# A change to a kernel

A Trainium2 kernel in raw Bass. Each change is traced through the code before it is run; then its result is given, and at the end why.

## The inputs

From the reference program:

~~~python
D_MODEL = 1024
BATCH = 1
SEQ = 1024
DEPTH = 1
CTX_LEN = 256
GRID_W = 64
N_MOD = 9
EPS = 1e-6
D_FF = 2816
ATTN_HEADS = 8
ATTN_KV_HEADS = 2
HEAD_DIM = 64
ROPE_AXIS_DIM = HEAD_DIM // 2
ROPE_THETA = 10000.0
BLOCK_Q = 128
GLA_HEADS = 4
GLA_DK = 64
GLA_DV = 128
GLA_RANK = 16
GLA_GATE_NORM = 16.0
GLA_CHUNK = 64
ATTN_Q_W = ATTN_HEADS * HEAD_DIM
ATTN_KV_W = ATTN_KV_HEADS * HEAD_DIM
GLA_K_W = GLA_HEADS * GLA_DK
GLA_V_W = GLA_HEADS * GLA_DV
N_BRANCH = 2
IN_SIZES = (ATTN_Q_W, ATTN_KV_W, ATTN_KV_W, GLA_K_W, GLA_K_W, GLA_V_W, GLA_V_W, 2 * GLA_RANK, N_BRANCH * D_MODEL)
IN_SPLITS = tuple(int(v) for v in np.cumsum(IN_SIZES)[:-1])
IN_WIDTH = int(sum(IN_SIZES))
kernel_name = "hybrid_gqa_gla_macaron_dit_layer"
_drawn_inputs = setup_inputs
def setup_inputs(seed: int = 0) -> dict:
    key = jax.random.key(seed)
    ks = jax.random.split(key, 19)
    def nrm(k, shape, scale):
        return jax.random.normal(k, shape, jnp.float32) * scale
    D = D_MODEL
    return {
        "x": nrm(ks[0], (BATCH, SEQ, D), 1.0),
        "c": nrm(ks[1], (BATCH, D), 1.0),
        "ctx": nrm(ks[2], (BATCH, CTX_LEN, D), 1.0),
        "c_ctx": nrm(ks[3], (D,), 1.0),
        "w_mod": nrm(ks[4], (DEPTH, D, N_MOD * D), 0.5 * D ** -0.5),
        "b_mod": nrm(ks[5], (DEPTH, N_MOD * D), 0.02),
        "g_norm": 1.0 + nrm(ks[6], (DEPTH, 3, D), 0.02),
        "w_ffn_up": nrm(ks[7], (DEPTH, 2, D, 2 * D_FF), D ** -0.5),
        "w_ffn_down": nrm(ks[8], (DEPTH, 2, D_FF, D), D_FF ** -0.5),
        "w_in": nrm(ks[9], (DEPTH, D, IN_WIDTH), D ** -0.5),
        "g_q": 1.0 + nrm(ks[10], (DEPTH, HEAD_DIM), 0.02),
        "g_k": 1.0 + nrm(ks[11], (DEPTH, HEAD_DIM), 0.02),
        "w_decay": nrm(ks[12], (DEPTH, 2, GLA_RANK, GLA_K_W), GLA_RANK ** -0.5),
        "b_decay": nrm(ks[13], (DEPTH, 2, GLA_K_W), 0.1),
        "g_gla": 1.0 + nrm(ks[14], (DEPTH, GLA_DV), 0.02),
        "w_branch": nrm(ks[15], (DEPTH, N_BRANCH, ATTN_Q_W, D), ATTN_Q_W ** -0.5),
        "b_gate": nrm(ks[16], (DEPTH, N_BRANCH * D), 0.1),
        "w_out": nrm(ks[17], (DEPTH, D, D), D ** -0.5),
        "g_final": 1.0 + nrm(ks[18], (D,), 0.02),
    }
def setup_inputs(seed=0):
    import zlib
    import numpy as np
    out = dict(_drawn_inputs(seed))
    spreads = {}
    factors = {'ctx': 5.422,
     'c_ctx': 4.585,
     'b_mod': 3.422,
     'g_norm': 8.0,
     'g_q': 8.0,
     'g_k': 8.0,
     'w_decay': 2.808,
     'b_decay': 8.0,
     'g_gla': 8.0,
     'b_gate': 8.0,
     'g_final': 2.904}
    for name, (base, spread) in spreads.items():
        noise = np.random.default_rng([zlib.crc32(name.encode()), seed]).standard_normal(out[name].shape)
        drawn = base * np.exp(spread * noise) if base else spread * noise
        out[name] = __import__('jax').numpy.asarray(drawn.astype(out[name].dtype))
    for name, factor in factors.items():
        out[name] = (out[name] * factor).astype(out[name].dtype)
    return out
~~~

## The kernel

This version passes the check below. Parts that the changes do not touch are left out, as marked.

~~~python
from contextlib import ExitStack
import concourse.bass as bass
from concourse import mybir
import numpy as np
F32 = mybir.dt.float32
F32R = mybir.dt.float32r
I32 = mybir.dt.int32
ALU = mybir.AluOpType
ACT = mybir.ActivationFunctionType
AX_X = mybir.AxisListType.X
P = 128
D = 1024
KT = D // P
SEQ = 1024
CTX = 256
TOK = SEQ + CTX
D_FF = 2816
EPS = 1e-6
HEADS, KV_HEADS, HD = 8, 2, 64
GLA_HEADS, DK, DV = 4, 64, 128
RANK = 16
GATE_NORM = 16.0
GRID_W = 64
ROPE_THETA = 10000.0
SCALE = HD ** -0.5
LAT = [(0, 512), (512, 512)]
ALL = LAT + [(1024, 256)]
C_Q, C_K, C_V = 0, 512, 640
C_GQ, C_GK, C_GV, C_GZ, C_LOW, C_GATE = 768, 1024, 1280, 1792, 2304, 2336
A_BMOD, A_GNORM, A_GFINAL, A_BGATE, A_C = 0, 72, 96, 104, 120
B_CCTX, B_BDEC, B_GGLA, B_GQ, B_GK = 0, 8, 12, 13, 14
B_ROWS = 15
N_LEVELS = 7
K_ID, K_ONES, K_BLK, K_PERM, K_MASK = 0, 1, 2, 3, 4
N_CONST = K_MASK + N_LEVELS
PANEL0 = 2
CHUNK = 128
N_CHUNKS = TOK // CHUNK
LAT_CHUNKS = SEQ // CHUNK
# ... lines 40 to 52 left out
def rope_tables():
    axis = HD // 2
    freqs = np.float32(ROPE_THETA) ** (-np.arange(0, axis, 2, dtype=np.float32) / np.float32(axis))
    t = np.arange(SEQ)
    row, col = (t // GRID_W).astype(np.float32), (t % GRID_W).astype(np.float32)
    ang = np.concatenate([row[:, None] * freqs, col[:, None] * freqs], axis=-1).astype(np.float32)
    d = np.arange(P)
    sign = np.where(d % HD < HD // 2, -1, 1).astype(np.float32)
    cos, sin = np.cos(ang).T, np.sin(ang).T
    return np.stack([cos[d % axis], sin[d % axis] * sign[:, None]]).astype(np.float32)
def build(nc, x, c, ctx_in, c_ctx, w_mod, b_mod, g_norm, w_ffn_up, w_ffn_down, w_in, g_q, g_k,
# ... lines 64 to 66 left out
    def at(name, kb, shape, dt=F32):
        return nc.alloc_sbuf_tensor_at(name, [P, *shape], dt, offset=base + int(kb * 1024))
    def sem(name):
        return stack.enter_context(nc.semaphore(name))
# ... lines 71 to 101 left out
    psum = stack.enter_context(nc.psum_tensor("psum", [P, 8 * 512], F32))
# ... lines 103 to 121 left out
    def split_panel(dve, p, n=1024):
        q, par = p
        dve.wait_ge(raw_loaded[par], 16 * q)
        dve.wait_ge(panel_used, 2 * q + par - 1)
        nc.vector.tensor_copy(wh[:, par, 0:n], raw[:, par, 0:n]).then_inc(panel_split, 1)
        dve.wait_ge(panel_split, 4 * q + 2 * par + 1)
        nc.vector.tensor_tensor(wl[:, par, 0:n], raw[:, par, 0:n], wh[:, par, 0:n].bitcast(F32),
                                ALU.subtract).then_inc(panel_split, 1)
    def pn(p):
        return (p // 2, p % 2)
    def load_panel(sp, p, dst, src):
        q, par = p
        sp.wait_ge(panel_split, 4 * q + 2 * par - 2)
        sp.dma_start(dst, src).then_inc(raw_loaded[par], 16)
    def wait_panel(pe, p):
        q, par = p
        pe.wait_ge(panel_split, 4 * q + 2 * par + 2)
    def three(pe, o, hi_w, lo_w, hi_x, lo_x, first, last):
        pe.matmul(o, hi_w, hi_x, start=first, stop=False)
        pe.matmul(o, hi_w, lo_x, start=False, stop=False)
        return pe.matmul(o, lo_w, hi_x, start=False, stop=last)
    MOD_BLOCKS = 9 * D // 512
    MOD_GROUP = MOD_BLOCKS // 3
    MOD_LATE = 4 * MOD_GROUP
    def mod_slot(p):
        return (mod_raw if p < MOD_LATE else mod_raw_late)[p % 3]
    def mod_load(sp, p):
        n, half = p // 2, p % 2
        if p >= 3:
            sp.wait_ge(mod_product, p - 2)
        src = w_mod[0].rearrange("(k p) n -> p k n", p=P)[:, 4 * half:4 * half + 4, n * 512:(n + 1) * 512]
        sp.dma_start(mod_slot(p)[:, :, :], src).then_inc(mod_loaded[p % 3], 16)
# ... lines 154 to 175 left out
    N_VEC_DMA = 12
# ... lines 177 to 196 left out
        def turn(n):
            pe.wait_ge(mod_copied, n + 1)
            for q in range(4):
                m = 4 * (n % MOD_GROUP) + q
                mm = pe.transpose(ps[3 + n // MOD_GROUP][:, 2 * m:2 * m + 2],
                                  mod_row[0:2, n % 2, q * P:(q + 1) * P], ident[0:2, 0:2])
            mm.then_inc(mod_turned, 1)
# ... lines 204 to 218 left out
    def mod_copy(dve, n):
        dve.wait_ge(mod_product, 2 * (n + 1))
        if n >= 2:
            dve.wait_ge(mod_turned, n - 1)
        nc.vector.tensor_copy(mod_row[0:2, n % 2, :], ps[6 + n % 2][0:2, :]).then_inc(mod_copied, 1)
# ... lines 224 to 236 left out
    def turn_evac(nc_copy, q, done):
        for i in range(TOK // P):
            u = 2 * i + q
            nc_copy(u, h0[:, 4 * q:4 * q + 4, i * P:(i + 1) * P],
                    ps[u % 6][:, :].rearrange("p (k t) -> p k t", k=4)).then_inc(done, 1)
    def load_act(act):
        act.wait_ge(cols_copied, 3)
        nc.scalar.activation(silu_c[:, :, 0], cols_a[:, A_C:A_C + 8], ACT.Silu).then_inc(silu_c_done, 1)
        nc.scalar.activation(silu_c[:, :, 1], cols_b[:, B_CCTX:B_CCTX + 8], ACT.Silu).then_inc(silu_c_done, 1)
        def copy(u, o, i):
            act.wait_ge(turned, u + 1)
            return nc.scalar.activation(o, i, ACT.Copy)
        turn_evac(copy, 1, turn_evac_s)
    def load_dve(dve):
        nc.vector.memset(eps, EPS).then_inc(cols_copied, 1)
        dve.wait_ge(cols_ready, 2)
        nc.vector.tensor_copy(cols_a[:, :], ps[7][:, 0:P]).then_inc(cols_copied, 1)
        nc.vector.tensor_copy(cols_b[:, 0:B_ROWS], ps[7][:, P:P + B_ROWS]).then_inc(cols_copied, 1)
        def copy(u, o, i):
            dve.wait_ge(turned, u + 1)
            return nc.vector.tensor_copy(o, i)
        turn_evac(copy, 0, turn_evac_v)
        dve.wait_ge(cols_copied, 3)
    class Norm:
# ... lines 261 to 264 left out
        def __init__(self, c0, i, h, hi, lo, chunks, final=None):
            self.i, self.h, self.hi, self.lo, self.chunks, self.final = i, h, hi, lo, chunks, final
            self.c0, self.u0 = c0, KT * c0
        def normed(self, eng, c):
            eng.wait_ge(self.lo_done, self.u0 + KT * (c + 1))
        def act(self, act, ready, early=False):
            C = len(self.chunks)
            def square(c, k):
                t0, w = self.chunks[c]
                u = c * KT + k
                ready(act, c, k)
                if u >= 2:
                    act.wait_ge(self.sq_used, self.u0 + u - 1)
                nc.scalar.activation(sq[:, u % 2, 0:w], self.h[:, k, t0:t0 + w], ACT.Square)\
                    .then_inc(self.sq_done, 1)
            def root(c):
                t0, w = self.chunks[c]
                if early:
                    act.wait_ge(self.total_done, c + 1)
                else:
                    act.wait_ge(self.sq_used, self.u0 + KT * (c + 1))
                nc.scalar.activation(rstd[:, t0:t0 + w], ps[c][:, 0:w], ACT.Sqrt, bias=eps, scale=1.0 / D)\
                    .then_inc(self.root_done, 1)
            def high(c, k):
                t0, w = self.chunks[c]
                s = 1 if t0 >= SEQ else 0
                u = c * KT + k
                act.wait_ge(self.scaled, self.u0 + u + 1)
                nc.scalar.activation(self.hi[:, k, t0:t0 + w], norm_t[:, u % 2, 0:w], ACT.Identity,
                                     bias=modv[:, 8 * 3 * self.i + k, s:s + 1]).then_inc(self.hi_done, 1)
# ... lines 295 to 310 left out
        def pe(self, pe):
            for c, (t0, w) in enumerate(self.chunks):
                for k in range(KT):
                    u = c * KT + k
                    pe.wait_ge(self.sq_done, self.u0 + u + 1)
                    pe.matmul(ps[c][:, 0:w], ones, sq[:, u % 2, 0:w], start=(k == 0), stop=(k == KT - 1))\
                        .then_inc(self.sq_used, 1)
# ... lines 318 to 331 left out
        def early_pe(self, pe, after):
            for c, (t0, w) in enumerate(self.chunks):
                pe.wait_ge(self.sq_used, KT * (c + 1))
                pe.matmul(ps[c][:, 0:w], ones, sq_sum[:, c % 2, 0:w], start=True, stop=True)\
                    .then_inc(self.total_done, 1)
                after(c)
        def inverse(self, dve, c):
            t0, w = self.chunks[c]
            dve.wait_ge(self.root_done, self.c0 + c + 1)
            nc.vector.reciprocal(rstd[:, t0:t0 + w], rstd[:, t0:t0 + w]).then_inc(self.rstd_done, 1)
        def dve(self, dve, after=lambda u: None, early=False):
# ... lines 343 to 345 left out
            def lo(u):
                c, k = divmod(u, KT)
                t0, w = self.chunks[c]
                s = 1 if t0 >= SEQ else 0
                dve.wait_ge(self.hi_done, self.u0 + u + 1)
                nc.vector.scalar_tensor_tensor(self.lo[:, k, t0:t0 + w], norm_t[:, u % 2, 0:w],
                                               modv[:, 8 * 3 * self.i + k, s:s + 1],
                                               self.hi[:, k, t0:t0 + w].bitcast(F32), ALU.add, ALU.subtract)\
                    .then_inc(self.lo_done, 1)
# ... lines 355 to 377 left out
    class Ffn:
        GROUPS = D_FF // 256
        def __init__(self, tag, f, gate_i, h, norm, hid_hi, hid_lo, chunks, panel0):
            self.f, self.gate_i, self.h, self.norm = f, gate_i, h, norm
            self.hh, self.hl, self.chunks, self.panel0 = hid_hi, hid_lo, chunks, panel0
            self.up_done = sem(f"up_done_{tag}")
            self.a_free = sem(f"a_free_{tag}")
            self.b_free = sem(f"b_free_{tag}")
            self.hid_done = sem(f"hid_done_{tag}")
            self.down_done = sem(f"down_done_{tag}")
            self.down_free = sem(f"down_free_{tag}")
            self.end_panel = panel0 + 6 * self.GROUPS
            self.down_banks = (6, 7, 5) if len(chunks) == 3 else (6, 7, 2, 5)
            self.n_down = len(self.down_banks)
        def run(self, eng, body):
            with eng.Fori(0, self.GROUPS - 1) as g:
                body(g, False)
            body(self.GROUPS - 1, True)
        def panel(self, g, j):
            return (3 * g + (self.panel0 + j) // 2, (self.panel0 + j) % 2)
        def slot(self, j):
            return (self.panel0 + j) % 2
        def sp(self, sp):
            up = w_ffn_up[0, self.f].rearrange("(k p) n -> p k n", p=P)
            down = w_ffn_down[0, self.f].rearrange("(k p) n -> p k n", p=P)
            def body(g, last):
                for j in range(4):
                    col = g * 256 + (j // 2) * P + (j % 2) * D_FF
                    load_panel(sp, self.panel(g, j), raw[:, self.slot(j), :].rearrange("p (k n) -> p k n", k=KT),
                               up[:, :, bass.ds(col, P)])
                for j in range(4, 6):
                    load_panel(sp, self.panel(g, j), raw[:, self.slot(j), :].rearrange("p (k n) -> p k n", k=2),
                               down[:, bass.ds(g * 2, 2), (j - 4) * 512:(j - 3) * 512])
            self.run(sp, body)
        def pe(self, pe):
            C = len(self.chunks)
# ... lines 414 to 445 left out
        def wait_up(self, eng, g, t, half, c):
            C = len(self.chunks)
            if c < C - 1:
                eng.wait_ge(self.up_done, g * (4 * (C - 1)) + ((2 * t + half) * (C - 1) + c + 1))
            else:
                eng.wait_ge(panel_used, g * 6 + (self.panel0 + 2 * t + half + 1))
        def act(self, act):
            C = len(self.chunks)
            act.sem_inc(self.a_free, C)
            def body(g, last):
                for t in range(2):
                    for c, (t0, w) in enumerate(self.chunks):
                        self.wait_up(act, g, t, 0, c)
                        act.wait_ge(self.b_free, g * (2 * C) + (t * C + c + 1))
                        nc.scalar.activation(silu_a[:, c, 0:w], ps[c][:, 0:w], ACT.Silu).then_inc(self.a_free, 1)
            self.run(act, body)
        def dve(self, dve):
            C = len(self.chunks)
# ... lines 464 to 505 left out
        def wait_end(self, eng):
            eng.wait_ge(self.down_free, self.n_down + 8 * len(self.chunks) * self.GROUPS)
    def result_pe(pe, ready):
        for i in range(SEQ // P):
            ready(pe, i)
            for q in range(2):
                u = 2 * i + q
                if u >= 6:
                    pe.wait_ge(fin_evac_s if q else fin_evac_v, (u - 6) // 2 + 1)
                for k in range(4):
                    mm = pe.transpose(ps[2 + u % 6][:, k * P:(k + 1) * P],
                                      y_fin[:, 4 * q + k, i * P:(i + 1) * P], ident)
                mm.then_inc(fin_turned, 1)
    def result_copy(eng, q, copy, done):
        for i in range(SEQ // P):
            u = 2 * i + q
            eng.wait_ge(fin_turned, u + 1)
            copy(y_rows[:, i, q * 512:(q + 1) * 512], ps[2 + u % 6][:, :]).then_inc(done, 1)
    def result_sp(sp):
        for i in range(SEQ // P):
            sp.wait_ge(fin_evac_v, i + 1)
            sp.wait_ge(fin_evac_s, i + 1)
            sp.dma_start(out[0, i * P:(i + 1) * P, :], y_rows[:, i, :]).then_inc(out_stored[i % 2], 16)
        for b in range(2):
            sp.wait_ge(out_stored[b], 16 * (SEQ // P // 2))
# ... lines 531 to 576 left out
    h_dram = nc.dram_tensor("h_saved", (P, KT, SEQ), F32, kind="Internal").ap()
    gate_dram = nc.dram_tensor("gates_saved", (20, P, SEQ), F32, kind="Internal").ap()
# ... lines 579 to 584 left out
    N_KEPT = len(win)
# ... lines 586 to 591 left out
    def win_sp(sp, panel0, ffn0, norm):
        w = w_in[0].rearrange("(k p) n -> p k n", p=P)
        for i, (col, width, _, _) in enumerate(win):
            p = panel0 + i
            load_panel(sp, pn(p), raw[:, p % 2, 0:KT * width].rearrange("p (k n) -> p k n", k=KT),
                       w[:, :, col:col + width])
            if i == 0:
                ffn0.wait_end(sp)
                sp.dma_start(h_dram, h0[:, :, 0:SEQ]).then_inc(h_saved, 16)
# ... lines 601 to 616 left out
    def win_act(act, panel0):
        act.wait_ge(h_saved, 16)
        inner, kept = 0, sum(len(ch) for _, _, ch, _ in win[:N_KEPT])
        for u, (i, c) in enumerate(win_units):
            _, m, chunks, target = win[i]
# ... lines 622 to 642 left out
    def win_dve(dve, panel0):
        for i, (_, width, _, _) in enumerate(win):
            if i >= 1:
                split_panel(dve, pn(panel0 + i), KT * width)
# ... lines 647 to 655 left out
    def gla_setup_sp(sp):
        sp.wait_ge(panel_split, 2 * merge_p0)
        mod_load(sp, MOD_LATE)
        mod_load(sp, MOD_LATE + 1)
        sp.wait_ge(dec_zero, 1)
        sp.dma_start(wdec[0:RANK, 0:256], w_decay[0, 0]).then_inc(dec_loaded, 16)
        sp.dma_start(wdec[RANK:2 * RANK, 256:512], w_decay[0, 1]).then_inc(dec_loaded, 16)
        for n in range(4):
            sp.wait_ge(saved[n], 16 * 10)
        for p in range(MOD_LATE + 2, 2 * MOD_BLOCKS):
            mod_load(sp, p)
# ... lines 667 to 689 left out
        def turn_keys(s):
            d, ch, _, _ = steps[s]
            if s >= 2:
                pe.wait_ge(g_kcopy, s - 1)
            for t in range(2):
                mm = pe.transpose(ps[s % 2][:, t * P:(t + 1) * P], kk[:, 2 * d + t, ch * P:(ch + 1) * P], ident)
            mm.then_inc(g_kt, 1)
# ... lines 697 to 765 left out
        def decayed_keys(j):
            dve.wait_ge(g_dexp, j + 1)
            nc.vector.tensor_tensor(kk[:, j, :], dexp[:, j % 2, :], gk_f[:, j % 2, :], ALU.mult).then_inc(g_kk, 1)
# ... lines 769 to 801 left out
    N_SCORES = N_LEVELS + 1
    def bank_of(par, cc):
        return 2 * (cc // 2) + par
# ... lines 805 to 856 left out
        def outputs(hf):
            dve.wait_ge(g_oz, hf + 1)
            for cp in range(2):
                for par in range(2):
                    src = ps[4 + 2 * cp + par][:, :].rearrange("p (c t i) -> p t c i", c=2, t=2)
                    dst = gla_o[:, par::2, hf * 512 + cp * 256:hf * 512 + cp * 256 + 256]\
                        .rearrange("p t (c i) -> p t c i", c=2)
                    nc.vector.tensor_copy(dst, src).then_inc(g_oc, 1)
# ... lines 865 to 876 left out
                def halves(a):
                    v = a.rearrange("p t (n r s) -> p t n r s", r=2, s=s)
                    return v[:, :, :, 0, :], v[:, :, :, 1, :]
# ... lines 880 to 890 left out
            def products(lv):
                g = hf * N_LEVELS + lv - 1
                dve.wait_ge(g_eq, 2 * g + 2)
                if lv >= 2 or hf > 0:
                    dve.wait_ge(g_sc, hf * N_SCORES + lv - 1)
                nc.vector.scalar_tensor_tensor(qcs[lv % 2][:, :, :], gq_f[:, :, tok], DK ** -0.5,
                                               eqs[lv % 2][:, :, :], ALU.mult, ALU.mult).then_inc(g_qk, 1)
                nc.vector.tensor_tensor(kcs[lv % 2][:, :, :], gk_f[:, :, tok], eks[lv % 2][:, :, :], ALU.mult)\
                    .then_inc(g_qk, 1)
            def take(lv):
                g = hf * N_SCORES + lv
                dve.wait_ge(g_sc, g + 1)
                for b in range(4):
                    par, cp = b % 2, b // 2
                    dst = scores[:, par, 2 * cp:2 * cp + 2, :, :].rearrange("p c t i -> p (c t) i")
                    src = ps[4 * (lv % 2) + b][:, :].rearrange("p (n i) -> p n i", i=P)
                    if lv == 0:
                        if hf > 0:
                            dve.wait_ge(g_oz, hf)
                        nc.vector.tensor_copy(dst, src).then_inc(g_pred, 1)
                    else:
                        dve.wait_ge(g_pred, 4 * g + b - 3)
                        m = cst[:, K_MASK + lv - 1:K_MASK + lv, :].bitcast(I32).to_broadcast([P, 4, P])
                        nc.vector.copy_predicated(dst, m, src).then_inc(g_pred, 1)
            differences(1)
            differences(2)
            if hf > 0:
                outputs(hf - 1)
            for d in range(2):
                dve.wait_ge(g_qde, 2 * hf + d + 1)
                nc.vector.scalar_tensor_tensor(qdec[:, d, :, :], gq_f[:, :, tok], DK ** -0.5, qdec[:, d, :, :],
                                               ALU.mult, ALU.mult).then_inc(g_qd, 1)
            for lv in range(N_SCORES):
                if lv + 1 < N_SCORES:
                    products(lv + 1)
                if lv + 3 < N_SCORES:
                    differences(lv + 3)
                take(lv)
        outputs(1)
    z_loaded, o_sq, o_ss, o_ln, o_rs, o_norm, o_gate, o_hi, o_lo = (
        sem(n) for n in ("z_loaded", "o_sq", "o_ss", "o_ln", "o_rs", "o_norm", "o_gate", "o_hi", "o_lo"))
    o_units = [(hd, c) for hd in range(GLA_HEADS) for c in range(2)]
    def gla_out_sp(sp):
        for n in range(4):
            sp.wait_ge(saved[n], 16 * 10)
        sp.wait_ge(g_oz, 2)
        sp.dma_start(gz_s[:, :, :], gate_dram[0:4].rearrange("n p t -> p n t")).then_inc(z_loaded, 16)
    def gla_out_act(act):
        def square(u):
            hd, c = o_units[u]
            if u >= 2:
                act.wait_ge(o_ss, u - 1)
            nc.scalar.activation(sq[:, u % 2, :], gla_o[:, hd, c * 512:(c + 1) * 512], ACT.Square).then_inc(o_sq, 1)
        act.wait_ge(g_oc, 8)
        square(0)
        for u in range(8):
            if u < 7:
                square(u + 1)
            act.wait_ge(o_ss, u + 1)
            nc.scalar.activation(gla_r[:, u, :], ps[u % 4][:, :], ACT.Ln, bias=eps, scale=1.0 / DV).then_inc(o_ln, 1)
        for half in range(2):
            act.wait_ge(o_ln, 4 * half + 4)
            r = gla_r[:, 4 * half:4 * half + 4, :]
            nc.scalar.activation(r, r, ACT.Exp, scale=-0.5).then_inc(o_rs, 1)
    def gla_out_pe(pe):
        for u in range(8):
            pe.wait_ge(o_sq, u + 1)
            if u >= 4:
                pe.wait_ge(o_ln, u - 3)
            pe.matmul(ps[u % 4][:, :], ones, sq[:, u % 2, :], start=True, stop=True).then_inc(o_ss, 1)
    def gla_out_dve(dve):
        dve.wait_ge(z_loaded, 16)
        for u, (hd, c) in enumerate(o_units):
            t = slice(c * 512, (c + 1) * 512)
            dve.wait_ge(o_rs, u // 4 + 1)
            nc.vector.scalar_tensor_tensor(gla_n[:, 0, :], gla_o[:, hd, t], cols_b[:, B_GGLA:B_GGLA + 1],
                                           gla_r[:, u, :], ALU.mult, ALU.mult).then_inc(o_norm, 1)
            dve.wait_ge(o_norm, u + 1)
            nc.vector.tensor_tensor(gla_n[:, 1, :], gla_n[:, 0, :], gz_s[:, hd, t], ALU.mult).then_inc(o_gate, 1)
            dve.wait_ge(o_gate, u + 1)
            nc.vector.tensor_copy(glah[:, hd, t], gla_n[:, 1, :]).then_inc(o_hi, 1)
            dve.wait_ge(o_hi, u + 1)
            nc.vector.tensor_tensor(glal[:, hd, t], gla_n[:, 1, :], glah[:, hd, t].bitcast(F32), ALU.subtract)\
                .then_inc(o_lo, 1)
    qk_units = [("k", 0, c) for c in range(3)] + [("q", t, c) for t in range(4) for c in range(2)]
    rotated_units = [u for u, (_, _, c) in enumerate(qk_units) if c < 2]
    qk_copies = [4 if kind == "k" else 2 for kind, _, _ in qk_units]
    qk_blocks = [(4 * c if kind == "k" else 10 + 8 * t + 4 * c, 4 * c if kind == "k" else 8 * t + 4 * c, ALL[c][1] // P)
                 for kind, t, c in qk_units]
    rope_loaded, k_sq, k_ss, k_root, k_inv, k_spread, k_r_done, k_norm, k_perm, k_a, k_b, k_rot, k_hi, k_lo = (
        sem(n) for n in ("rope_loaded", "k_sq", "k_ss", "k_root", "k_inv", "k_spread", "k_r_done", "k_norm", "k_perm", "k_a", "k_b",
                         "k_rot", "k_hi", "k_lo"))
    v_turned, v_hi, v_lo = sem("v_turned"), sem("v_hi"), sem("v_lo")
    def qk_src(unit):
        kind, t, c = unit
        t0, w = ALL[c]
        if kind == "k":
            return k_f[:, t0:t0 + w], t0, w
        return q_f[:, t, t0:t0 + w], t0, w
    def qk_sp(sp):
        sp.dma_start(rope_t[:, :, :], rope.rearrange("a p t -> p a t")).then_inc(rope_loaded, 16)
    def qk_act(act):
        def square(u):
            src, _, w = qk_src(qk_units[u])
            if u >= 2:
                act.wait_ge(k_ss, u - 1)
            nc.scalar.activation(qk_sq[:, u % 2, 0:w], src, ACT.Square).then_inc(k_sq, 1)
        for u in range(len(qk_units)):
            square(u)
        act.wait_ge(k_ss, len(qk_units))
        nc.scalar.activation(qk_c[:, :, :], ps[0][:, 0:84].rearrange("p (n h) -> p n h", h=2), ACT.Sqrt,
                             bias=eps, scale=1.0 / HD).then_inc(k_root, 1)
        act.wait_ge(k_inv, 1)
        for dst, n0, n in ((k_r[:, :, :], 0, 10), (q_r[:, 0:16, :], 10, 16), (q_r[:, 16:32, :], 26, 16)):
            nc.scalar.activation(dst.rearrange("p n (h d) -> p n h d", h=2),
                                 qk_c[:, n0:n0 + n, :].unsqueeze(3).to_broadcast([P, n, 2, HD]), ACT.Copy)\
                .then_inc(k_spread, 1)
        for u, (kind, t, c) in enumerate(qk_units):
            t0, w = ALL[c]
            act.wait_ge(k_rot, u + 1)
            for half in range(2):
                own = slice(HD * half, HD * half + HD)
                other = slice(HD * (1 - half), HD * (1 - half) + HD)
                r = rot[own, u % 2, 0:w]
                if kind == "q":
                    nc.scalar.activation(qs[own, 2 * t + half, t0:t0 + w], r, ACT.Copy).then_inc(k_hi, 1)
                else:
                    for o in (own, other):
                        nc.scalar.activation(kh[o, half, t0:t0 + w], r, ACT.Copy).then_inc(k_hi, 1)
    def qk_pe(pe):
        pe.wait_ge(o_ln, 8)
        for u, (n0, _, n) in enumerate(qk_blocks):
            pe.wait_ge(k_sq, u + 1)
            for b in range(n):
                mm = pe.matmul(ps[0][:, 2 * (n0 + b):2 * (n0 + b) + 2], qk_sq[:, u % 2, b * P:(b + 1) * P],
                               cst[:, K_BLK, ::HD], start=True, stop=True)
            mm.then_inc(k_ss, 1)
        for n in range(3):
            for b in range(4 if n < 2 else 2):
                kt = 4 * n + b
                mm = pe.transpose(ps[4 + n][:, b * P:(b + 1) * P], v_f[:, kt * P:(kt + 1) * P], ident)
            mm.then_inc(v_turned, 1)
        pe.wait_ge(v_lo, 3)
        def spread(u):
            kind, t, c = qk_units[u]
            _, n0, n = qk_blocks[u]
            pe.wait_ge(k_spread, 1 if kind == "k" else 2 + t // 2)
            if u - 4 in rotated_units:
                pe.wait_ge(k_norm, rotated_units.index(u - 4) + 1)
            elif u >= 4:
                pe.wait_ge(k_rot, u - 3)
            for b in range(n):
                w = (k_r if kind == "k" else q_r)[:, n0 + b, :]
                mm = pe.matmul(ps[u % 4][:, b * P:(b + 1) * P], w, ident, start=True, stop=True)
            mm.then_inc(k_r_done, 1)
        for u in range(4):
            spread(u)
        m = 0
        for u in range(len(qk_units)):
            if u in rotated_units:
                pe.wait_ge(k_norm, m + 1)
                if m >= 2:
                    pe.wait_ge(k_b, m - 1)
                pe.matmul(ps[6 + m % 2][:, :], cst[:, K_PERM, :], qn[:, m % 2, :], start=True, stop=True)\
                    .then_inc(k_perm, 1)
                m += 1
            if u + 4 < len(qk_units):
                spread(u + 4)
    def qk_dve(dve):
        dve.wait_ge(k_root, 1)
        nc.vector.reciprocal(qk_c[:, :, :], qk_c[:, :, :]).then_inc(k_inv, 1)
        dve.wait_ge(o_lo, 8)
        for n in range(3):
            m = 4 if n < 2 else 2
            src = ps[4 + n][:, 0:m * P].rearrange("p (b g d) -> p b g d", b=m, g=2)
            dve.wait_ge(v_turned, n + 1)
            nc.vector.tensor_copy(vv[:, 4 * n:4 * n + m, :, 0, :], src).then_inc(v_hi, 1)
            dve.wait_ge(v_hi, n + 1)
            nc.vector.tensor_tensor(vv[:, 4 * n:4 * n + m, :, 1, :], src,
                                    vv[:, 4 * n:4 * n + m, :, 0, :].bitcast(F32), ALU.subtract).then_inc(v_lo, 1)
        def low(u):
            kind, t, c = qk_units[u]
            t0, w = ALL[c]
            dve.wait_ge(k_hi, sum(qk_copies[:u + 1]))
            for half in range(2):
                own = slice(HD * half, HD * half + HD)
                other = slice(HD * (1 - half), HD * (1 - half) + HD)
                r = rot[own, u % 2, 0:w]
                if kind == "q":
                    hd = 2 * t + half
                    nc.vector.tensor_tensor(qs[other, hd, t0:t0 + w], r, qs[own, hd, t0:t0 + w].bitcast(F32),
                                            ALU.subtract).then_inc(k_lo, 1)
                else:
                    for o in (own, other):
                        nc.vector.tensor_tensor(kl[o, half, t0:t0 + w], r, kh[own, half, t0:t0 + w].bitcast(F32),
                                                ALU.subtract).then_inc(k_lo, 1)
        dve.wait_ge(rope_loaded, 16)
        def normed(u, dst, done):
            kind = qk_units[u][0]
            src, _, w = qk_src(qk_units[u])
            g = cols_b[:, (B_GK if kind == "k" else B_GQ):(B_GK if kind == "k" else B_GQ) + 1]
            dve.wait_ge(k_r_done, u + 1)
            nc.vector.scalar_tensor_tensor(dst, src, g, ps[u % 4][:, 0:w], ALU.mult, ALU.mult).then_inc(done, 1)
        def rotate(u):
            m = rotated_units.index(u)
            _, t0, w = qk_src(qk_units[u])
            dve.wait_ge(k_norm, m + 1)
            nc.vector.tensor_tensor(rot[:, u % 2, 0:w], qn[:, m % 2, 0:w], rope_t[:, 0, t0:t0 + w], ALU.mult)\
                .then_inc(k_a, 1)
            dve.wait_ge(k_perm, m + 1)
            nc.vector.tensor_tensor(rot_b[:, m % 2, 0:w], ps[6 + m % 2][:, 0:w], rope_t[:, 1, t0:t0 + w],
                                    ALU.mult).then_inc(k_b, 1)
            dve.wait_ge(k_a, m + 1)
            dve.wait_ge(k_b, m + 1)
            nc.vector.tensor_tensor(rot[:, u % 2, 0:w], rot[:, u % 2, 0:w], rot_b[:, m % 2, 0:w], ALU.add)\
                .then_inc(k_rot, 1)
        normed(0, qn[:, 0, :], k_norm)
        for u, (_, _, c) in enumerate(qk_units):
            if u + 1 in rotated_units:
                normed(u + 1, qn[:, rotated_units.index(u + 1) % 2, :], k_norm)
            if u >= 1:
                low(u - 1)
            if u in rotated_units:
                rotate(u)
            else:
                normed(u, rot[:, u % 2, 0:ALL[c][1]], k_rot)
        low(len(qk_units) - 1)
    N_K_LO = sum(qk_copies)
    s_lat, s_ctx, mx_done, nm_done, exp_lat, exp_ctx, rt_done, ri_done, dg_done = (
        sem(n) for n in ("s_lat", "s_ctx", "mx_done", "nm_done", "exp_lat", "exp_ctx", "rt_done", "ri_done", "dg_done"))
    t_done, p_hi, p_lo, pv_done = (sem(n) for n in ("t_done", "p_hi", "p_lo", "pv_done"))
    ot_done, os_done, a_hi, a_lo = (sem(n) for n in ("ot_done", "os_done", "a_hi", "a_lo"))
    Q_BLOCKS = SEQ // P
    N_STEP = HEADS * Q_BLOCKS
    N_PAIR = N_STEP // 2
    TGROUPS = [(0, 4), (4, 8), (8, 10)]
    TG = len(TGROUPS)
    K_TILES = TOK // P
    def latent_scores(i):
        return psum[:, SEQ * (i % 2):SEQ * (i % 2 + 1)]
    context_scores = ps[4][:, 0:CTX]
    def turned_of(i, r):
        a, b = TGROUPS[r]
        return ps[5 + (TG * i + r) % 2][:, 0:(b - a) * P]
    def att_pe(pe):
        pe.wait_ge(k_lo, N_K_LO)
        pe.wait_ge(v_lo, 3)
        def score(i, context):
            hd, qt = divmod(i, Q_BLOCKS)
            kv = hd // (HEADS // KV_HEADS)
            if context and i >= 1:
                pe.wait_ge(exp_ctx, i)
            if not context and i >= 2:
                pe.wait_ge(exp_lat, i - 1)
            for t0, w in ALL[2:] if context else LAT:
                o = context_scores if context else latent_scores(i)[:, t0:t0 + w]
                q = qs[:, hd, qt * P:(qt + 1) * P]
                pe.matmul(o, q, kh[:, kv, t0:t0 + w], start=True, stop=False)
                mm = pe.matmul(o, q, kl[:, kv, t0:t0 + w], start=False, stop=True)
            mm.then_inc(s_ctx if context else s_lat, 1)
        def turn(i, groups):
            pe.wait_ge(exp_lat, i + 1)
            pe.wait_ge(dg_done, i + 1)
            for r in groups:
                a, b = TGROUPS[r]
                n = TG * i + r
                if n >= 2:
                    pe.wait_ge(p_lo, n - 1)
                for kt in range(a, b):
                    mm = pe.matmul(turned_of(i, r)[:, (kt - a) * P:(kt - a + 1) * P],
                                   probs[i % 3][:, kt * P:(kt + 1) * P], diag[:, i % 2, :], start=True, stop=True)
                mm.then_inc(t_done, 1)
        def values(v, tiles):
            kv = 2 * v // Q_BLOCKS // (HEADS // KV_HEADS)
            pe.wait_ge(p_lo, 2 * TG * (v + 1))
            if v >= 1:
                pe.wait_ge(os_done, v)
            o = ps[7][:, 0:256]
            for kt in tiles:
                w = vv[:, kt, kv, :, :].rearrange("p a d -> p (a d)")
                pe.matmul(o, w, pth[:, v % 2, kt, :], start=(kt == 0), stop=False)
                mm = pe.matmul(o, w, ptl[:, v % 2, kt, :], start=False, stop=(kt == K_TILES - 1))
            if K_TILES - 1 in tiles:
                mm.then_inc(pv_done, 1)
        score(0, False)
        score(0, True)
        score(1, False)
        for i in range(N_STEP + 4):
            if 2 <= i < N_STEP + 2:
                turn(i - 2, (2,))
            if i + 1 < N_STEP:
                score(i + 1, True)
            if i >= 4:
                values((i - 4) // 2, range(5, K_TILES) if i % 2 else range(0, 5))
            if 1 <= i <= N_STEP:
                turn(i - 1, (0, 1))
            if i + 2 < N_STEP:
                score(i + 2, False)
    def att_act(act):
        def exp_context(i):
            act.wait_ge(nm_done, i + 1)
            if i >= 3:
                act.wait_ge(t_done, TG * (i - 2))
            nc.scalar.activation(probs[i % 3][:, SEQ:TOK], context_scores, ACT.Exp, bias=nmax[:, i:i + 1],
                                 scale=SCALE, accum_out=rs[:, i, 1:2]).then_inc(exp_ctx, 1)
        def exp_latent(i):
            nc.scalar.activation(probs[i % 3][:, 0:SEQ], latent_scores(i), ACT.Exp, bias=nmax[:, i:i + 1],
                                 scale=SCALE, accum_out=rs[:, i, 0:1]).then_inc(exp_lat, 1)
        def high(i, groups):
            v = i // 2
            if v >= 2:
                act.wait_ge(pv_done, v - 1)
            for r in groups:
                a, b = TGROUPS[r]
                act.wait_ge(t_done, TG * i + r + 1)
                nc.scalar.activation(pth[:, v % 2, a:b, (i % 2) * P:(i % 2 + 1) * P],
                                     turned_of(i, r).rearrange("p (k q) -> p k q", q=P), ACT.Copy).then_inc(p_hi, 1)
        def fold(v):
            act.wait_ge(pv_done, v + 1)
            if v >= 2:
                act.wait_ge(os_done, v - 1)
            nc.scalar.activation(att_t[0:HD, 0, v % 2, :], ps[7][HD:P, 0:256], ACT.Copy)\
                .then_inc(ot_done, 1)
        for i in range(N_STEP + 4):
            if i < N_STEP:
                exp_context(i)
            if 2 <= i < N_STEP + 2:
                high(i - 2, (2,))
            if i < N_STEP:
                exp_latent(i)
            if i >= 5 and i % 2 == 1:
                fold((i - 5) // 2)
            if 1 <= i <= N_STEP:
                high(i - 1, (0, 1))
    def att_dve(dve):
        def maxima(i):
            dve.wait_ge(s_lat, i + 1)
            nc.vector.reduce_max(mtot[:, i, 0:1], latent_scores(i), AX_X).then_inc(mx_done, 1)
            dve.wait_ge(s_ctx, i + 1)
            nc.vector.reduce_max(mtot[:, i, 1:2], context_scores, AX_X).then_inc(mx_done, 1)
        def bias(i):
            dve.wait_ge(mx_done, 2 * (i + 1))
            nc.vector.tensor_scalar(nmax[:, i:i + 1], mtot[:, i, 0:1], mtot[:, i, 1:2], -SCALE, ALU.max, ALU.mult)\
                .then_inc(nm_done, 1)
        def low(i, r):
            v = i // 2
            a, b = TGROUPS[r]
            q = slice((i % 2) * P, (i % 2 + 1) * P)
            dve.wait_ge(p_hi, TG * i + r + 1)
            nc.vector.tensor_tensor(ptl[:, v % 2, a:b, q], turned_of(i, r).rearrange("p (k q) -> p k q", q=P),
                                    pth[:, v % 2, a:b, q].bitcast(F32), ALU.subtract).then_inc(p_lo, 1)
        def total(i):
            dve.wait_ge(exp_ctx, i + 1)
            dve.wait_ge(exp_lat, i + 1)
            nc.vector.tensor_tensor(rtot[:, i:i + 1], rs[:, i, 0:1], rs[:, i, 1:2], ALU.add).then_inc(rt_done, 1)
        def inverse(i):
            dve.wait_ge(rt_done, i + 1)
            nc.vector.reciprocal(rinv[:, i:i + 1], rtot[:, i:i + 1]).then_inc(ri_done, 1)
        def diagonal(i):
            dve.wait_ge(ri_done, i + 1)
            if i >= 2:
                dve.wait_ge(t_done, TG * (i - 1))
            nc.vector.tensor_scalar(diag[:, i % 2, :], ident, rinv[:, i:i + 1], None, ALU.mult).then_inc(dg_done, 1)
        def finish(v, stage):
            hd, qb = divmod(v, Q_BLOCKS // 2)
            rows = slice(HD * (hd % 2), HD * (hd % 2) + HD)
            q = slice(qb * 256, (qb + 1) * 256)
            if stage == 0:
                dve.wait_ge(ot_done, v + 1)
                nc.vector.tensor_tensor(att_t[rows, 1, v % 2, :], ps[7][0:HD, 0:256],
                                        att_t[0:HD, 0, v % 2, :], ALU.add).then_inc(os_done, 1)
            elif stage == 1:
                dve.wait_ge(os_done, v + 1)
                nc.vector.tensor_copy(ah[rows, hd // 2, q], att_t[rows, 1, v % 2, :]).then_inc(a_hi, 1)
            else:
                dve.wait_ge(a_hi, v + 1)
                nc.vector.tensor_tensor(al[rows, hd // 2, q], att_t[rows, 1, v % 2, :],
                                        ah[rows, hd // 2, q].bitcast(F32), ALU.subtract).then_inc(a_lo, 1)
        for i in range(N_STEP + 5):
            before = 1 <= i <= N_STEP
            if i < N_STEP:
                maxima(i)
            if before:
                total(i - 1)
            if i < N_STEP:
                bias(i)
            if before:
                inverse(i - 1)
            for r in range(TG):
                if 2 <= i < N_STEP + 2:
                    low(i - 2, r)
                if r == 0 and before:
                    diagonal(i - 1)
                if i >= 6 and i % 2 == 0:
                    finish((i - 6) // 2, r)
    gate_loaded = [sem("gate_loaded0"), sem("gate_loaded1")]
    m_done, m_t1, m_t2, m_sum, m_hi, m_lo = (sem(n) for n in ("m_done", "m_t1", "m_t2", "m_sum", "m_hi", "m_lo"))
    w_done, w_res = sem("w_done"), sem("w_res")
    h_back = sem("h_back")
    def merge_sp(sp, panel0):
        wb = w_branch[0].rearrange("b (k p) n -> p (b k) n", p=P)
        sp.wait_ge(a_lo, N_PAIR)
        for n in range(KT):
            load_panel(sp, pn(panel0 + n), raw[:, (panel0 + n) % 2, :].rearrange("p (k n) -> p k n", k=KT),
                       wb[:, :, n * P:(n + 1) * P])
            if n >= 2:
                sp.wait_ge(m_t2, 2 * (n - 1))
            sp.dma_start(merge_gate[:, n % 2, :, :],
                         gate_dram[4:20].rearrange("(b n) p t -> p b n t", b=2)[:, :, n, :])\
                .then_inc(gate_loaded[n % 2], 16)
        wo = w_out[0].rearrange("(k p) n -> p k n", p=P)
        for n in range(KT):
            load_panel(sp, pn(panel0 + KT + n), raw[:, (panel0 + KT + n) % 2, :].rearrange("p (k n) -> p k n", k=KT),
                       wo[:, :, n * P:(n + 1) * P])
            if n == 0:
                sp.wait_ge(panel_used, panel0 + KT)
                sp.wait_ge(h_saved, 16)
                sp.dma_start(h1[:, :, :], h_dram).then_inc(h_back, 16)
    def merge_pe(pe, panel0):
        pe.wait_ge(a_lo, N_PAIR)
        for n in range(KT):
            p = panel0 + n
            wait_panel(pe, pn(p))
            for b, (hi, lo) in enumerate(((ah, al), (glah, glal))):
                for c, (t0, w) in enumerate(LAT):
                    u = 4 * n + 2 * b + c
                    if u >= 8:
# ... lines 1318 to 1384 left out
    def once(f):
        return lambda eng, c, k: f(eng) if (c, k) == (0, 0) else None
    block = stack.enter_context(nc.Block())
    @block.sync
    def _(sp):
        load_sp(sp)
        ffn0.sp(sp)
        win_sp(sp, win_p0, ffn0, norm1)
        gla_setup_sp(sp)
        gla_out_sp(sp)
        qk_sp(sp)
        merge_sp(sp, merge_p0)
        ffn1.sp(sp)
        result_sp(sp)
# ... lines 1399 to 1401 left out
        def ready0(act):
            act.wait_ge(turn_evac_v, 10)
            act.wait_ge(turn_evac_s, 10)
# ... lines 1405 to 1474 left out
_INS = ["x", "c", "ctx", "c_ctx", "w_mod", "b_mod", "g_norm", "w_ffn_up", "w_ffn_down", "w_in", "g_q", "g_k",
        "w_decay", "b_decay", "g_gla", "w_branch", "b_gate", "w_out", "g_final"]
_OUTS = [((1, SEQ, D), "float32")]
def kernel(**inputs):
# ... lines 1479 to 1487 left out
    for name, a in given.items():
        arrays[f"in_{name}_dram"] = a
        args.append(nc.dram_tensor(f"in_{name}_dram", a.shape, _mybir.dt.from_np(a.dtype), kind="ExternalInput").ap())
    for i, (shape, dtype) in enumerate(_OUTS):
        dt = _mybir.dt.from_np(_np.dtype(dtype))
        args.append(nc.dram_tensor(f"out_{i}_dram", shape, dt, kind="ExternalOutput").ap())
# ... lines 1494 to 1498 left out
~~~

## The check

Each version is built for the chip and then run in the instruction-level simulator with its race detector on. The run must end, and the outputs must be finite and agree with the reference within bounds. A version can fail by a data race, a semaphore race, a deadlock, NaN or inf, wrong values, a read of memory that it has not written, or a refusal by the build. The simulator fills memory that was never written with NaN and refuses most reads of bytes that still belong to an earlier tile.

## Change 1, to the kernel above

~~~diff
--- before.py
+++ after.py
@@ -1097,6 +1097,8 @@
             dve.wait_ge(k_norm, m + 1)
             nc.vector.tensor_tensor(rot[:, u % 2, 0:w], qn[:, m % 2, 0:w], rope_t[:, 0, t0:t0 + w], ALU.mult)\
                 .then_inc(k_a, 1)
+            if u >= 1:
+                low(u - 1)
             dve.wait_ge(k_perm, m + 1)
             nc.vector.tensor_tensor(rot_b[:, m % 2, 0:w], ps[6 + m % 2][:, 0:w], rope_t[:, 1, t0:t0 + w],
                                     ALU.mult).then_inc(k_b, 1)
@@ -1108,12 +1110,11 @@
         for u, (_, _, c) in enumerate(qk_units):
             if u + 1 in rotated_units:
                 normed(u + 1, qn[:, rotated_units.index(u + 1) % 2, :], k_norm)
-            if u >= 1:
-                low(u - 1)
             if u in rotated_units:
                 rotate(u)
             else:
                 normed(u, rot[:, u % 2, 0:ALL[c][1]], k_rot)
+                low(u - 1)
         low(len(qk_units) - 1)
     N_K_LO = sum(qk_copies)
     s_lat, s_ctx, mx_done, nm_done, exp_lat, exp_ctx, rt_done, ri_done, dg_done = (
~~~

### Trace

1. The diff by hunk.
 - Hunk 1, `rotate(u)`: `low(u - 1)` is inserted after the `k_a` multiply and before `dve.wait_ge(k_perm, m + 1)`. It touches `rot[:, (u-1)%2]`, `qs`/`kh`/`kl`, a wait on `k_hi`, and increments of `k_lo`.
 - Hunk 2, unit loop: `low(u - 1)` ahead of the branch is removed. The else branch calls `low(u - 1)` after `normed(u, rot[...], k_rot)`.
 - Shapes, banks and allocations are unchanged.

2. Coverage of calls. `qk_units` has 11 entries: u=0,1 are latent keys, u=2 is context keys, u=3..10 are queries. Only u=2 is not rotated. In the new order u=0 makes no low call, u=1 calls low(0) in `rotate(1)`, u=2 calls low(1) in the else branch, u=3 calls low(2), u=10 calls low(9), and the tail calls low(10). Each unit appears once, so `N_K_LO` = 4·3+2·8 = 28 is still reached. The else branch never runs with u=0.

3. Can `low(u-1)` now wait on something behind it? It waits `k_hi >= sum(qk_copies[:u])`: 4 for low(0), 8 for low(1), 12 for low(2), 14 for low(3), 26 for low(9). ACT supplies these after `act.wait_ge(k_rot, u + 1)`, hence `k_rot >= u` for unit u-1. That increment comes from the previous trip's add, or from `normed(2)`, already ahead on the queue. ACT's printed copies need nothing else from this trip. No cycle here.

4. PE side. `spread(6)` needs `k_rot >= 3`, given by `normed(2)`. On DVE at u=2, `normed(3)` comes first and needs `k_r_done >= 4`, which the four initial spreads give. Perm 2 needs `k_norm >= 3` and `k_b >= 1`, both issued by then. At u=10, m=9, perm 9 needs `k_norm >= 10` and `k_b >= 8`, available before `rotate(10)`. No wait needs the delayed low first, so deadlock closes.

5. Does `rotate(u)` overwrite data still needed? Its multiply writes `rot[:, u%2]`, last used by unit u-2. For u=4 that is unit 2: low(2) ran inside `rotate(3)` after waiting `k_hi >= 12`, so ACT's reads are over. For u=10, low(8) ran in `rotate(9)`, waiting `k_hi >= 24`. For u=3, low(1) ran after `normed(2)`, waiting `k_hi >= 8`. For u=2, `normed(2)` writes slot 0, and low(0) in `rotate(1)` had waited `k_hi >= 4`. ACT against DVE closes on every trip.

6. The slot read by the inserted low has parity (u-1)%2, while the multiply just wrote u%2; 512-column slots do not meet. The final add in `rotate` still waits `k_a` and `k_b` at m+1. The low operands are the same legal tensors as before.

7. DVE reading then writing one slot. For ordinary trips low(u-2) sits before the `k_b` multiply of `rotate(u-1)`, and the add waits on that `k_b`, so a later instruction has finished before slot u%2 is rewritten. The exception is u=3: low(1) reads `rot[:,1]`, then `normed(4)` writes `qn[:,1]`, then the multiply writes `rot[:,1]`. `k_norm >= 3` comes from `normed(3)`, issued before low(1), so it proves nothing about low(1). Before the change, low(2)'s wait for `k_hi >= 12` stood between and implied that `normed(2)`, behind low(1), had ended. Is this a race? Both accesses are DVE, read first and write later. The Trainium skill on VectorE describes a strict FIFO queue, with a drain between starts; its warning says this drain does not make a later read see an earlier write, which is the opposite direction. The write follows the read in the stream, with an instruction between them. Values stay right; a detector demanding a semaphore for same-engine write-after-read remains a small risk.

8. Other buffers. `rot_b[:, m%2]` is rewritten after low(u-1)'s `k_hi` wait, implying every earlier `k_rot`, including the add that last read it. `qn` of the opposite parity is written by `normed(u+1)` after `rotate(u-1)` waited `k_perm` and `k_a`; unchanged. At u=3, `normed(4)` writes `qn[:,1]`, last read in `rotate(1)`, likewise waited. PSUM banks 6 and 7 keep PE's `k_b >= m-1` guard. Attention still waits `k_lo >= 28`.

9. Weighing: counts, slots and waits agree. The riskiest access is the multiply of `rotate(3)` on `rot[:,1]` after low(1), ordered by the DVE queue, with ACT's readers closed by `k_hi >= 8`. A pass is forecast, with a data race there as the main alternative.

Verdict before the run: it passes the check (chance of passing: 73 in 100).

### Result

The version failed with a data race.

~~~text
RaceCondition: Single-core race (core 0)
WRITE(rot_122) without proper synchronization with prior op READ(rot_122) which is DVE instruction #1188, but this WRITE is only synchronized with DVE instructions through #1185.
Prior Instruction I-12353 : DVE TensorTensor out=[dt.float32r@kl_130_set+164352:[[2560, 64], [1, 512]]] in=[dt.float32@rot_122_set+512:[[1024, 64], [1, 512]], dt.float32@kh_129_set+512:[[2560, 64], [1, 512]]] op=AluOpType.subtract  update:S[k_lo]++1
Current Instruction I-12359 : DVE TensorTensor wait:S[k_norm]>=3 out=[dt.float32@rot_122_set+512:[[1024, 128], [1, 512]]] in=[dt.float32@qn_121_set:[[1024, 128], [1, 512]], dt.float32@rope_t_120_set:[[2048, 128], [1, 512]]] op=AluOpType.mult  update:S[k_a]++1
~~~

## Trying a fix

Step 7 found this hazard: at u=3, DVE #1188 is the second subtraction of `low(1)`, reading `rot` slot 1; the flagged write is `rotate(3)`'s multiply, whose `k_norm` wait for 3 covers only through #1185. A repair must wait on `k_lo` for `low(u - 2)` there.

~~~diff
--- before.py
+++ after.py
@@ -1096,4 +1096,6 @@
             _, t0, w = qk_src(qk_units[u])
             dve.wait_ge(k_norm, m + 1)
+            if u >= 2:
+                dve.wait_ge(k_lo, sum(qk_copies[:u - 1]))
             nc.vector.tensor_tensor(rot[:, u % 2, 0:w], qn[:, m % 2, 0:w], rope_t[:, 0, t0:t0 + w], ALU.mult)\
                 .then_inc(k_a, 1)
~~~

For u=3 the wait asks for 8, exactly the four increments each of `low(0)` and `low(1)`; at u=10 it asks for 24, through `low(8)`. All are already ahead on the DVE queue, so no cycle arises. `normed(2)` writing slot 0 is covered by the `k_b` wait for 2, issued after `low(0)`. Attention's total of 28 stays. The remaining risk is a second ordering gap behind the first. Chance of passing: 93 in 100.

The patched version passed the check.

The run confirms that the added `k_lo` wait ends the race and leaves every count reachable; the patched version was not run on a chip. The patch cures the fault. The try's "must" was too strong: at u=3 a `k_norm` wait for 4 would also reach past `low(1)`, since `normed(4)` is behind it on the queue (not run). Order is new only at u=3, where the multiply gives up starting before `low(1)` ends; from u=4 on, the add's `k_b` wait already covered the read. The moved calls stay. `normed(2)` needs no mending: `rotate(1)` waited for `k_b` at 2, behind `low(0)`.

## Why change 1 failed

The rule comes from the message: for these two DVE instructions the earlier read still needs a wait or an explicit drain that covers its completion. Before the change that was `low(2)`'s `k_hi` wait, ahead of `rotate(3)`, which reached back through ACT to `normed(2)`, then behind `low(1)`. Harm on a chip is unclear: the Trainium skill's PSUM page calls VectorE's queue strict FIFO, and its VectorE warning concerns a read after a write (not run).

The trace in hindsight. Step 7 went wrong. It found the exact pair and the protection lost, then closed the question on FIFO order, assuming that a write behind a read on DVE needs no semaphore.

No step showed that the detector accepts queue order. The printed code hinted the other way: `rotate` waits on its own engine's `k_a` and `k_b`, and other DVE pairs carry such waits too. In `rotate` those follow an earlier write that the add reads, so they are a hint, not proof.

Step 7's "with an instruction between them" is true but proves nothing, since the multiply of `rotate(3)` does not wait for `normed(4)`. Step 9 credited "the DVE queue" with the ordering, and so repeats the error. The counts in steps 2, 3 and 5 and the closure of ordinary trips through `k_b` hold; the patched version relies on the counts and passed.

To carry over. When a read is moved behind the instruction whose semaphore used to prove it finished, check that a wait or an explicit drain before the slot's next write still covers that read, even when both are on DVE; this detector does not take DVE's queue order alone as synchronisation.
